# A change to a kernel

A Trainium2 kernel in Tile. Each change is traced through the code before it is run; then its result is given, and at the end why.

## The inputs

From the reference program:

~~~python
D_MODEL = 1024
BATCH = 1
SEQ = 2048
DEPTH = 1
GRID_W = 64
CTX_LEN = 256
D_MIX = D_MODEL
RET_DIM = 64
RET_WIDTH = D_MIX // 2
RET_HEADS = RET_WIDTH // RET_DIM
RWKV_DIM = 64
RWKV_WIDTH = D_MIX - RET_WIDTH
RWKV_HEADS = RWKV_WIDTH // RWKV_DIM
DECAY_LORA = 64
ICLR_LORA = 64
GATE_LORA = 128
CHUNK = 128
CONV_W = 3
N_EXPERTS = 16
EC_CAPACITY = 2
D_EXPERT = D_MODEL
ROPE_BASE = 10000.0
NORM_EPS = 1e-6
RWKV_GN_EPS = 64e-5
RET_COLS = 5 * RET_WIDTH
RWKV_SPLITS = (RWKV_WIDTH, RWKV_WIDTH, RWKV_WIDTH, DECAY_LORA, DECAY_LORA, ICLR_LORA, GATE_LORA, GATE_LORA)
RWKV_COLS = sum(RWKV_SPLITS)
D_IN = RET_COLS + RWKV_COLS
kernel_name = 'hybrid_retention_rwkv7_ecmoe_dit_layer'
_drawn_inputs = setup_inputs
def setup_inputs(seed: int = 0) -> dict:
    key = jax.random.key(seed)
    ks = jax.random.split(key, 24)
    nrm = lambda k, shape, s: s * jax.random.normal(k, shape, jnp.float32)
    L, D, W, E, F = DEPTH, D_MODEL, RWKV_WIDTH, N_EXPERTS, D_EXPERT
    return {
        'x': nrm(ks[0], (BATCH, SEQ, D), 1.0),
        'c': nrm(ks[1], (BATCH, D), 1.0),
        'ctx': nrm(ks[2], (BATCH, CTX_LEN, D), 1.0),
        'c_ctx': nrm(ks[3], (D,), 1.0),
        'w_mod': nrm(ks[4], (L, D, 6 * D), 0.5 * D ** -0.5),
        'b_mod': nrm(ks[5], (L, 6 * D), 0.02),
        'norm_gains': 1.0 + nrm(ks[6], (L, 4, D), 0.1),
        'w_in': nrm(ks[7], (L, D, D_IN), D ** -0.5),
        'rwkv_conv': jnp.array([0.3, 1.0, 0.3], jnp.float32)[None, :, None] + nrm(ks[8], (L, CONV_W, RWKV_COLS), 0.05),
        'rwkv_w0': jnp.linspace(-6.0, -1.0, W, dtype=jnp.float32) + nrm(ks[9], (L, 2, W), 0.1),
        'rwkv_w2': nrm(ks[10], (L, 2, DECAY_LORA, W), 0.5 * DECAY_LORA ** -0.5),
        'rwkv_a0': nrm(ks[11], (L, W), 0.1),
        'rwkv_a2': nrm(ks[12], (L, ICLR_LORA, W), 0.5 * ICLR_LORA ** -0.5),
        'rwkv_g2': nrm(ks[13], (L, 2, GATE_LORA, W), GATE_LORA ** -0.5),
        'rwkv_k_k': 0.85 + nrm(ks[14], (L, W), 0.05),
        'rwkv_k_a': 1.0 + nrm(ks[15], (L, W), 0.05),
        'rwkv_r_k': nrm(ks[16], (L, W), 0.1),
        'rwkv_lnx_w': 1.0 + nrm(ks[17], (L, W), 0.1),
        'rwkv_lnx_b': nrm(ks[18], (L, W), 0.02),
        'w_out': nrm(ks[19], (L, D_MIX, D), D_MIX ** -0.5),
        'w_router': nrm(ks[20], (L, D, E), D ** -0.5),
        'w_gate': nrm(ks[21], (L, E, D, F), D ** -0.5),
        'w_up': nrm(ks[22], (L, E, D, F), D ** -0.5),
        'w_down': nrm(ks[23], (L, E, F, D), F ** -0.5),
    }
def setup_inputs(seed=0):
    import zlib
    import numpy as np
    out = dict(_drawn_inputs(seed))
    spreads = {}
    factors = {'rwkv_lnx_b': 6.423}
    for name, (base, spread) in spreads.items():
        noise = np.random.default_rng([zlib.crc32(name.encode()), seed]).standard_normal(out[name].shape)
        drawn = base * np.exp(spread * noise) if base else spread * noise
        out[name] = __import__('jax').numpy.asarray(drawn.astype(out[name].dtype))
    for name, factor in factors.items():
        out[name] = (out[name] * factor).astype(out[name].dtype)
    return out
~~~

## The kernel

This version passes the check below. Parts that the changes do not touch are left out, as marked.

~~~python
from contextlib import ExitStack
import numpy as np
import concourse.bass as bass
import concourse.tile as tile
from concourse import mybir
from concourse._compat import with_exitstack
F32 = mybir.dt.float32
F32R = mybir.dt.float32r
BF16 = mybir.dt.bfloat16
I32 = mybir.dt.int32
AF = mybir.ActivationFunctionType
OP = mybir.AluOpType
AX = mybir.AxisListType
PSUM = bass.MemoryType.PSUM
D = 1024
T = 2048
TC = 256
HD = 64
W = 512
KT = 8
RET = 2560
# ... lines 22 to 24 left out
DECAY_RATE = float(np.exp(np.float32(-0.5)))
# ... lines 26 to 68 left out
def body(ctx: ExitStack, tc, a, out, scratch, stop=None, only=None):
    nc = tc.nc
    g = K()
    consts = ctx.enter_context(tc.tile_pool(name="consts", bufs=1))
    ident = consts.tile([128, 128], F32, name="ident")
# ... lines 74 to 78 left out
    w_in = a["w_in"].rearrange("l d n -> (l d) n")
# ... lines 80 to 87 left out
    def params():
        with tc.tile_pool(name="pp", bufs=2) as pool, tc.tile_pool(name="ppp", bufs=2, space=PSUM) as pps:
            raw = pool.tile([128, 128], F32, name="praw", bufs=1)
            nc.vector.memset(raw, 0.0)
            def rows(r0, src, n):
                nc.sync.dma_start(out=raw[r0:r0 + n, :], in_=src.rearrange("o (n c) -> (o n) c", c=128))
            conv = a["rwkv_conv"].rearrange("l t n -> (l t) n")
            for t in range(3):
                rows(P_CONV + 16 * t, conv[t:t + 1, 0:1664], 13)
                nc.sync.dma_start(out=raw[P_CONV + 16 * t + 13:P_CONV + 16 * t + 14, 0:64],
                                  in_=conv[t:t + 1, 1664:1728])
                rows(P_CONV + 16 * t + 14, conv[t:t + 1, 1728:1984], 2)
            w0 = a["rwkv_w0"].rearrange("l t n -> (l t) n")
            for t in range(2):
                rows(P_W0 + 4 * t, w0[t:t + 1, :], 4)
            for r0, name in ((P_A0, "rwkv_a0"), (P_KK, "rwkv_k_k"), (P_KA, "rwkv_k_a"), (P_RK, "rwkv_r_k")):
                rows(r0, a[name], 4)
            rows(P_G, gains[0:1, :], 8)
            rows(P_C, a["c"], 8)
            nc.sync.dma_start(out=raw[P_C + 8:P_C + 16, :], in_=a["c_ctx"].rearrange("(n c) -> n c", c=128))
            rows(P_B, b_mod[:, 0:2048], 16)
            pt = pps.tile([128, 128], F32, name="pt")
            nc.tensor.transpose(pt, raw, ident)
            nc.vector.tensor_copy(prm, pt[:, 0:P_N])
# ... lines 112 to 118 left out
            wv = w_mod.rearrange("(k p) n -> p k n", p=128)
            pm = pps.tile([128, 16, 2], F32, name="pm", bufs=1)
            for j in range(8):
                w = pool.tile([128, KT, 256], F32, name="wm", bufs=3)
                nc.sync.dma_start(out=w, in_=wv[:, :, 256 * j:256 * j + 256])
# ... lines 124 to 128 left out
            nc.vector.tensor_add(sh1, pm[:, 0:8, :], bb[:, 0:8, None].to_broadcast([128, 8, 2]))
            nc.vector.tensor_add(s1, pm[:, 8:16, :], bb[:, 8:16, None].to_broadcast([128, 8, 2]))
            nc.vector.tensor_scalar(s1, s1, 1.0, None, op0=OP.add)
            nc.vector.tensor_mul(s1, s1, prm[:, P_G:P_G + 8, None].to_broadcast([128, 8, 2]))
# ... lines 133 to 135 left out
    if not only:
        nc.vector.tensor_scalar(nk_k, prm[:, P_KK:P_KK + 4], -1.0, None, op0=OP.mult)
    ka1 = consts.tile([128, 4], F32, name="ka1")
    if not only:
        nc.vector.tensor_scalar(ka1, prm[:, P_KA:P_KA + 4], -1.0, 1.0, op0=OP.mult, op1=OP.add)
    eps1 = consts.tile([128, 1], F32, name="eps1")
    nc.vector.memset(eps1, EPS)
    NTOK = T + TC
    g.r, g.nkk, g.b, g.km = (scratch(n, [4, 128, NTOK]) for n in ("s_r", "s_nkk", "s_b", "s_km"))
    g.sf, g.sb = (scratch(n, [4, 128, NTOK]) for n in ("s_sf", "s_sb"))
# ... lines 146 to 151 stand in the diff
            nc.sync.dma_start(out=xt[r0:r0 + ap.shape[0], :], in_=ap)
        junk = pool.tile([128, D], F32, name="hjunk", bufs=1)
        ss = pool.tile([128, 1], F32, name="hss", bufs=6)
        nc.scalar.activation(junk[:n], xt[:n], AF.Square, accum_out=ss[:n])
        nc.scalar.activation(ss[:n], ss[:n], AF.Sqrt, scale=1.0 / D, bias=eps1[:n])
        nc.vector.reciprocal(ss[:n], ss[:n])
        nc.vector.tensor_scalar(xt[:n], xt[:n], ss[:n], None, op0=OP.mult)
        return xt
    def spread(pool, pps, tiles, n, s, hi, lo, c0):
        m = len(tiles) * n
        for k in range(KT):
            pt = pps.tile([128, 512], F32, name="ht", bufs=3)
            for i, xt in enumerate(tiles):
                nc.tensor.transpose(pt[:, i * n:(i + 1) * n], xt[:n, 128 * k:128 * k + 128], ident[:n, :n])
            h = pool.tile([128, 512], F32, name="hh", bufs=3)
            nc.scalar.activation(h[:, :m], pt[:, :m], AF.Identity, scale=s1[:, k, s:s + 1], bias=sh1[:, k, s:s + 1])
            nc.scalar.copy(out=hi[:, k, c0:c0 + m], in_=h[:, :m])
            nc.vector.tensor_sub(lo[:, k, c0:c0 + m], h[:, :m], hi[:, k, c0:c0 + m].bitcast(F32))
    def prep_halo():
        with tc.tile_pool(name="ph", bufs=1) as pool, tc.tile_pool(name="php", bufs=1, space=PSUM) as pps:
# ... lines 172 to 174 left out
        prep_halo()
    HALOS = {511: 0, 512: 1, 1535: 2, 1536: 3}
    def u_pass(segs):
        width = sum(n + 2 for _, _, n in segs)
        with ExitStack() as es:
            big = es.enter_context(tc.tile_pool(name="ub", bufs=1))
# ... lines 181 to 187 stand in the diff
                c0 = 0
                for s, t0, n in segs:
                    src = ctx_d if s else x_d
                    for tok, col in ((t0 - 1, c0), (t0 + n, c0 + 1 + n)):
                        for i, dst in enumerate((hi, lo)):
                            hv = zero if s or tok < 0 or tok >= T else halo[:, :, i, HALOS[tok]:HALOS[tok] + 1]
                            nc.vector.tensor_copy(dst[:, :, col:col + 1], hv.bitcast(F32))
                    for o in range(0, n, 512):
                        m = min(512, n - o)
                        xs = [normed(pool, src, 128, [(0, src[t0 + o + j:t0 + o + j + 128, :])])
                              for j in range(0, m, 128)]
# ... lines 199 to 208 stand in the diff
        wv = w_in.rearrange("(k p) n -> p k n", p=128)
        NP = len(pieces)
        ntok = sum(p[2] for p in pieces)
        offs = [sum(p[2] for p in pieces[:i]) for i in range(NP)]
        def weights(*cols):
            raw = wp.tile([128, KT, 256], F32, name="wraw")
            n = 0
            for c, m in cols:
                nc.sync.dma_start(out=raw[:, :, n:n + m], in_=wv[:, :, c:c + m])
                n += m
            h = wp.tile([128, KT, 256], F32R, name="whi")
            l = wp.tile([128, KT, 256], F32R, name="wlo")
            for k in range(0, KT, 4):
                nc.scalar.copy(out=h[:, k:k + 4, :n], in_=raw[:, k:k + 4, :n])
                nc.vector.tensor_sub(l[:, k:k + 4, :n], raw[:, k:k + 4, :n], h[:, k:k + 4, :n].bitcast(F32))
            return h, l
        def col_of(s, t0):
            return T + t0 if s else t0
        base_p = tp
        def conv(w, wc, m, pi, prow, dst):
            h, l = w
            s, t0, n, c0 = pieces[pi]
            for o in range(0, n, 256):
                ps = pps.tile([128, 258], F32, name="pu", bufs=3)
                cs_ = slice(c0 + o, c0 + o + 258)
                for k in range(KT):
                    for j, (x, y) in enumerate(((h, hi), (l, hi), (h, lo))):
# ... lines 236 to 239 left out
                t1 = base_p.tile([128, 256], F32, name="cv1", bufs=2)
                nc.scalar.activation(t1[:m], ps[:m, 1:257], AF.Copy, scale=w_[1])
                t2 = base_p.tile([128, 256], F32, name="cv2", bufs=2)
                nc.vector.scalar_tensor_tensor(t2[:m], ps[:m, 0:256], w_[0], t1[:m], op0=OP.mult, op1=OP.add)
                nc.vector.scalar_tensor_tensor(d, ps[:m, 2:258], w_[2], t2[:m], op0=OP.mult, op1=OP.add)
        iclr = tp.tile([128, 4, ntok], F32, name="iclr")
        sub = ExitStack()
        tp = sub.enter_context(tc.tile_pool(name="ul", bufs=1, reuse_waits="tile"))
        lw = tp.tile([128, 2, W], F32, name="lw")
# ... lines 249 to 251 left out
        g2 = tp.tile([128, 2, W], F32, name="g2")
        nc.sync.dma_start(out=g2, in_=a["rwkv_g2"].rearrange("l t r n -> r (l t) n"))
        wt = weights((RET + 1536, 128), (RET + 1664, 64))
        for pi, (s, t0, n, _) in enumerate(pieces):
            tw = tp.tile([128, 512], F32, name="tw", bufs=2)
# ... lines 257 to 260 left out
            for hp in range(4):
                cs_ = slice(128 * hp, 128 * hp + 128)
                for d, dst in enumerate((g.sf, g.sb)):
# ... lines 264 to 266 left out
                    sg = tp.tile([128, 512], F32, name="sg", bufs=3)
# ... lines 268 to 275 left out
        wt = weights((RET + 1728, 256))
        for pi, (s, t0, n, _) in enumerate(pieces):
            if s:
                continue
            for d in range(2):
                sg = tp.tile([128, 512], F32, name="sg", bufs=3)
                conv(wt, 128 * d, 128, pi, 14 + d, sg)
                nc.scalar.activation(sg[:, :n], sg[:, :n], AF.Sigmoid)
                for j in range(0, n, 128):
                    ps = pps.tile([128, 512], F32, name="pz", bufs=2)
                    nc.tensor.matmul(ps, sg[:, j:j + 128], g2[:, d, :], start=True, stop=True)
                    gt = tp.tile([128, 512], F32, name="gt", bufs=2)
                    nc.scalar.copy(out=gt, in_=ps)
                    nc.scalar.dma_start(out=g.g[d][t0 + j:t0 + j + 128, :], in_=gt)
        sub.close()
        sub = ExitStack()
        tp = sub.enter_context(tc.tile_pool(name="uk", bufs=1, reuse_waits="tile"))
# ... lines 293 to 295 left out
        for bi in range(0, 12, 2):
            wt = weights(*[(RET + base[nm] + 128 * hp, 128) for nm, hp in blocks[bi:bi + 2]])
            for j in range(2):
                nm, hp = blocks[bi + j]
                if nm == "k":
                    kms[hp] = tp.tile([128, ntok], F32, name="km", bufs=2)
                for pi, (s, t0, n, _) in enumerate(pieces):
                    if nm == "r" and s:
                        continue
                    c = col_of(s, t0)
                    cv = tp.tile([128, 512], F32, name="cv", bufs=2)
                    conv(wt, 128 * j, 128, pi, base[nm] // 128 + hp, cv)
                    km = kms[hp][:, offs[pi]:offs[pi] + n]
                    if nm == "k":
                        k_piece(cv[:, :n], iclr[:, hp, offs[pi]:offs[pi] + n], km, hp, c, n, tp, pps)
                    elif nm == "r":
                        nc.sync.dma_start(out=g.r[hp, :, c:c + n], in_=cv[:, :n])
                        rk = tp.tile([128, 512], F32, name="rk", bufs=2)
                        nc.vector.scalar_tensor_tensor(rk[:, :n], cv[:, :n], prm[:, P_RK + hp:P_RK + hp + 1], km,
                                                       op0=OP.mult, op1=OP.mult)
# ... lines 316 to 319 left out
                        nc.vector.tensor_copy(dots[:, t0 // 128:t0 // 128 + n // 128, 2 * hp:2 * hp + 2],
                                              ps[:, :n // 128, :])
                    else:
                        ps = pps.tile([128, 4, 128], F32, name="pz", bufs=2)
                        for i in range(n // 128):
                            nc.tensor.transpose(ps[:, i, :], cv[:, 128 * i:128 * i + 128], ident)
                        vt = tp.tile([128, 4, 128], F32, name="gt", bufs=2)
                        nc.scalar.copy(out=vt[:, :n // 128], in_=ps[:, :n // 128])
# ... lines 328 to 368 stand in the diff
        ps = pps.tile([128, 512], F32, name="pz", bufs=2)
        nc.tensor.matmul(ps[:, :n], blk, sq[:, :n], start=True, stop=True)
        rn = tp.tile([128, 512], F32, name="rn", bufs=2)
        nc.scalar.activation(rn[:, :n], ps[:, :n], AF.Sqrt)
        nc.vector.tensor_scalar(rn[:, :n], rn[:, :n], 1e-12, None, op0=OP.max)
        nc.vector.reciprocal(rn[:, :n], rn[:, :n])
        nk = tp.tile([128, 512], F32, name="nk", bufs=2)
        nc.vector.scalar_tensor_tensor(nk[:, :n], k, nk_k[:, hp:hp + 1], rn[:, :n], op0=OP.mult, op1=OP.mult)
        nc.sync.dma_start(out=g.nkk[hp, :, c:c + n], in_=nk[:, :n])
        b = tp.tile([128, 512], F32, name="b", bufs=2)
        nc.vector.scalar_tensor_tensor(b[:, :n], nk[:, :n], -1.0, ic, op0=OP.mult, op1=OP.mult)
        nc.sync.dma_start(out=g.b[hp, :, c:c + n], in_=b[:, :n])
        t = tp.tile([128, 512], F32, name="sq", bufs=2)
        nc.vector.tensor_scalar(t[:, :n], ic, prm[:, P_KA + hp:P_KA + hp + 1], ka1[:, hp:hp + 1],
                                op0=OP.mult, op1=OP.add)
        nc.gpsimd.tensor_mul(km, t[:, :n], k)
        nc.sync.dma_start(out=g.km[hp, :, c:c + n], in_=km)
# ... lines 386 to 390 left out
    C = 64
    NB = 256
    g.y = [scratch(n, [T, W]) for n in ("s_yf", "s_yb")]
    def rwkv():
        with ExitStack() as es:
            one = es.enter_context(tc.tile_pool(name="s1", bufs=1))
            two = es.enter_context(tc.tile_pool(name="s2", bufs=2))
            pps = es.enter_context(tc.tile_pool(name="sp", bufs=1, space=PSUM))
            sc = one.tile([128, 642], F32, name="scan")
            nc.sync.dma_start(out=sc, in_=a["c_scan"])
# ... lines 401 to 457 stand in the diff
                ab = one.tile([128, 2, 2, 8, C], F32, name="ab")
                st.rb = two.tile([128, 2, 2, 8, C], F32, name="rb")
                nz = 1 if is_ctx else 2
                for q in range(2):
                    for m in range(2):
                        for hh in range(2):
                            ps = pps.tile([128, 4, 128], F32, name="pA", bufs=2)
                            p = slice(64 * hh, 64 * hh + 64)
                            for s in range(4):
                                nc.tensor.matmul(ps[:, s, 0:64 * nz], bkv[p, s, m, q, :],
                                                 av[p, s, 2 * m + q, 0:nz, :], start=True, stop=True)
                            for z, dst in ((0, ab), (1, st.rb))[:nz]:
                                nc.vector.tensor_mul(dst[:, q, m, hh:8:2, :], ps[:, :, 64 * z:64 * z + 64],
# ... lines 471 to 487 stand in the diff
                        r0 = 64 * q + 32 * b2
                        src = ab[r0:r0 + 32, q].rearrange("p m h (y z t) -> p t y z (m h)", y=2, z=2)[:, :, b2]
                        src = rev(src)
                        nc.vector.transpose(out=xp[r0:r0 + 32].rearrange("p t j -> p (t j)"), in_=src)
                ma = one.tile([128, 16, 16], F32, name="ma")
                rj = (lambda x: x[:, :, ::-1]) if d else (lambda x: x)
                nc.vector.tensor_scalar(ma, rj(xp[:, :, 0:16]), half[:, 0:1], None, op0=OP.mult)
                nc.vector.scalar_tensor_tensor(ma, rj(xp[:, :, 16:32]), half[:, 1:2], ma, op0=OP.mult, op1=OP.add)
                dm = one.tile([128, 16, 16], F32, name="dm")
                nc.gpsimd.tensor_copy(dm, eye.rearrange("p (t j) -> p t j", j=16))
                for j in range(15):
                    tmp = one.tile([128, 256], F32, name="dtmp", bufs=2)
                    tv = tmp[:, 0:(15 - j) * (j + 1)].rearrange("p (t c) -> p t c", c=j + 1)
                    sh = [128, 15 - j, j + 1]
                    nc.gpsimd.tensor_mul(tv, ma[:, j + 1:16, j:j + 1].to_broadcast(sh),
                                         dm[:, j:j + 1, 0:j + 1].to_broadcast(sh))
                    nc.gpsimd.tensor_add(dm[:, j + 1:16, 0:j + 1], dm[:, j + 1:16, 0:j + 1], tv)
# ... lines 505 to 511 stand in the diff
                        for dst, view in ((Dt, "p z t j -> p t z j"), (Dn, "p z t j -> p j z t")):
                            o = dst[r0:r0 + 32].rearrange("p u (y z t) -> p t y z u", y=2, z=2)[:, :, b2]
                            i_ = dx[r0:r0 + 32].rearrange(view)
                            nc.vector.transpose(out=rev(o), in_=i_[:, :, :, ::-1] if d else i_)
                xn = one.tile([128, 16, C], F32, name="xn")
                for q in range(2):
                    p = slice(64 * q, 64 * q + 64)
                    nc.gpsimd.tensor_mul(xn[p], ab[p, q].rearrange("p m h t -> p (m h) t"),
                                         off[p, None, :].to_broadcast([64, 16, 64]))
                def units(fn, evac):
                    for m in range(2):
                        ps = pps.tile([128, 8, C], F32, name="pD", bufs=2)
# ... lines 524 to 527 left out
                H = [slice(0, 64), slice(64, 128)]
                qt = one.tile([128, 16, C], F32, name="qt")
                units(lambda ps, q, m, h: nc.tensor.matmul(ps[H[q], h, :], xn[H[q], 8 * m + h, :],
                                                           Dn[H[q], 8 * m + h, :], start=True, stop=True),
                      lambda ps, m: nc.scalar.copy(out=qt[:, 8 * m:8 * m + 8, :], in_=ps))
                y = Dt
                for it in range(3):
                    yn = one.tile([128, 16, C], F32, name="hy", bufs=2)
                    units(lambda ps, q, m, h: nc.tensor.matmul(ps[H[q], h, :], qt[H[q], 8 * m + h, :],
                                                               y[H[q], 8 * m + h, :], start=True, stop=True),
# ... lines 538 to 544 stand in the diff
                      lambda ps, m: nc.scalar.copy(out=f0[:, 8 * m:8 * m + 8, :], in_=ps))
                def put_u(ps, m):
                    for q in range(2):
# ... lines 548 to 554 stand in the diff
                        for s in range(4):
                            for hh in range(2):
                                nc.tensor.matmul(ps[H[hh], m, s, :], at[H[q], m, s, 64 * hh:64 * hh + 64],
                                                 y[H[q], 8 * m + 2 * s + hh, :], start=True, stop=True)
                    nc.scalar.copy(out=st.pt[:, q:4:2], in_=ps)
                return st
            pc = pps.tile([128, 3, 2, 4, C], F32, name="pC", bufs=1)
            def chain(st, store, last):
                d = st.d
                H = [slice(0, 64), slice(64, 128)]
                hc = lambda h: slice(64 * h, 64 * h + 64)
                by_hh = lambda x: x.rearrange("p (s h t) -> p h s t", h=2, t=C)
                pus, pys, pz = (pc[:, 0, 0], pc[:, 1, 0]), (pc[:, 1, 1], pc[:, 2, 0]), pc[:, 0, 1]
                o2 = (1, 0) if d else (0, 1)
                for m in o2:
                    for q in o2:
                        c = 2 * m + q
                        z = Z[d]
                        if z is not None:
                            for h in range(8):
                                s, hh = h // 2, h % 2
                                nc.tensor.matmul(pus[hh][H[q], s, :], st.pt[H[hh], c, s, :], z[H[hh], s, :],
                                                 start=True, stop=True)
                            for hh in range(2):
                                uv = by_hh(st.uv[H[q], q, m, :])[:, hh]
                                nc.vector.tensor_add(uv, pus[hh][H[q]], uv)
                        if not (last and c == (0 if d else 3)):
                            for h in range(8):
                                s, hh = h // 2, h % 2
                                nc.tensor.matmul(pz[H[hh], s, :], st.bkt[:, q, m, s, 64 * hh:64 * hh + 64],
                                                 st.uv[:, q, m, hc(h)], start=True, stop=True)
                            zn = one.tile([128, 4, C], F32, name=f"z{d}", bufs=3)
                            wb = st.w[:, :, c:c + 1].to_broadcast([128, 4, C])
                            if z is None:
                                nc.vector.tensor_mul(zn, pz, wb)
                            else:
                                zt = one.tile([128, 4, C], F32, name="zt", bufs=2)
                                nc.vector.tensor_add(zt, pz, z)
                                nc.vector.tensor_mul(zn, zt, wb)
                            Z[d] = zn
                        if not st.ctx:
                            for h in range(8):
                                s, hh = h // 2, h % 2
                                o = pys[hh][H[q], s, :]
                                nc.tensor.matmul(o, st.r[H[hh], s, c, :], z[H[hh], s, :], start=True, stop=False)
# ... lines 600 to 606 stand in the diff
            jobs = []
            for i in range(9):
                for d in range(2):
                    if i == 0:
                        t0, col = T, T
                        y0 = None
                    else:
                        t0 = col = NB * (8 - i) if d else NB * (i - 1)
# ... lines 615 to 623 stand in the diff
        return
    g.mod = scratch("s_mod", [4, D])
    def mod_rows():
        with tc.tile_pool(name="mr", bufs=2) as pool, tc.tile_pool(name="mrp", bufs=1, space=PSUM) as pps:
            ones = pool.tile([128, 1], F32, name="ones", bufs=1)
            nc.vector.memset(ones, 1.0)
            for j in range(4):
                acc = pool.tile([128, D], F32, name="macc")
                for k in range(KT):
                    w = pool.tile([128, D], F32, name="mw", bufs=3)
                    nc.sync.dma_start(out=w, in_=w_mod[128 * k:128 * k + 128, 2048 + D * j:2048 + D * j + D])
                    if k == 0:
                        nc.gpsimd.tensor_scalar(acc, w, g.cs[:, k:k + 1], None, op0=OP.mult)
                    else:
                        t = pool.tile([128, D], F32, name="mt")
                        nc.gpsimd.tensor_scalar(t, w, g.cs[:, k:k + 1], None, op0=OP.mult)
                        nc.gpsimd.tensor_add(acc, acc, t)
                row = pool.tile([1, D], F32, name="mrow")
                bm = pool.tile([1, D], F32, name="mb")
                nc.sync.dma_start(out=bm, in_=b_mod[:, 2048 + D * j:2048 + D * j + D])
# ... lines 644 to 648 left out
    if only and only != "s":
        csl = consts.tile([128, KT], F32, name="csil")
        raw = consts.tile([8, 128], F32, name="craw")
        nc.sync.dma_start(out=raw, in_=a["c"].rearrange("o (n c) -> (o n) c", c=128))
        with tc.tile_pool(name="dbg", bufs=1, space=PSUM) as pps:
            pt = pps.tile([128, 8], F32, name="dbgp")
            nc.tensor.transpose(pt, raw, ident[:8, :8])
            nc.scalar.activation(csl, pt, AF.Sigmoid)
            nc.vector.tensor_mul(csl, csl, pt)
        g.cs = csl
        d_ = scratch("s_dots", [128, 128])
# ... lines 660 to 663 left out
    g.x1, g.h2 = scratch("s_x1", [T, D]), scratch("s_h2", [T, D])
    NT = T // 128
    logits = consts.tile([128, NT, 16], F32, name="logits")
    def bcast(ap, n):
        return bass.AP(tensor=ap.tensor, offset=ap.offset, ap=[[0, 128], [1, n]])
    def out_phase():
        with ExitStack() as es:
            one = es.enter_context(tc.tile_pool(name="o1", bufs=1))
            two = es.enter_context(tc.tile_pool(name="o2", bufs=2))
            pps = es.enter_context(tc.tile_pool(name="op", bufs=1, space=PSUM))
            H = [slice(0, 64), slice(64, 128)]
# ... lines 675 to 685 left out
            rows = {}
            for name, src in (("gt", g.mod[0:1, :]), ("sh2", g.mod[1:2, :]), ("sc2", g.mod[2:3, :]),
                              ("gpm", gains[1:2, :]), ("gpf", gains[2:3, :])):
                rows[name] = (two.tile([128, D], F32, name="lat") if name[0] == "g" and name != "gt" else
                              one.tile([128, D], F32, name="row_" + name))
                nc.sync.dma_start(out=rows[name], in_=bcast(src, D))
            for name, src in (("lnw", a["rwkv_lnx_w"]), ("lnb", a["rwkv_lnx_b"])):
                rows[name] = one.tile([128, W], F32, name="row_" + name)
# ... lines 694 to 699 left out
            wh = one.tile([128, KT, D], F32R, name="woh")
            wl = one.tile([128, KT, D], F32R, name="wol")
            for k in range(KT):
                raw = two.tile([128, D], F32, name="lat")
# ... lines 704 to 706 left out
            def kv(S, k, v, d, name, bufs):
# ... lines 708 to 736 left out
            for i in range(NT):
                r0 = 128 * i
                u = two.tile([128, RET], F32, name="ret")
# ... lines 740 to 753 left out
                    ps = pps.tile([128, 4, 128], F32, name="pt", bufs=1)
# ... lines 755 to 765 left out
                    ps = pps.tile([128, 4, 128], F32, name="ps", bufs=2)
# ... lines 767 to 770 left out
                for d in range(2):
                    S = Sb[i] if d else Sf
                    py = pps.tile([128, 2, 512], F32, name="py", bufs=1)
# ... lines 774 to 825 left out
                    ps = pps.tile([128, 4, 128], F32, name="pt", bufs=1)
# ... lines 827 to 853 left out
                hT = one.tile([128, KT, 128], F32, name="junk")
                for j in range(2):
                    ps = pps.tile([128, 4, 128], F32, name="pt", bufs=1)
# ... lines 857 to 874 left out
    CAP = 256
    def moe_phase():
        with ExitStack() as es:
# ... lines 878 to 881 left out
            with tc.tile_pool(name="tk", bufs=1) as one, tc.tile_pool(name="tkp", bufs=1, space=PSUM) as pps:
# ... lines 883 to 900 left out
                    ps = pps.tile([16, 4, 128], F32, name="pr", bufs=2)
# ... lines 902 to 944 left out
                cum = one.tile([128, 256], F32, name="tcum")
# ... lines 946 to 957 left out
                    ps = pps.tile([128, 128], F32, name="pr", bufs=2)
# ... lines 959 to 961 left out
    def experts(es, aux, pos, slots):
        wp = es.enter_context(tc.tile_pool(name="ew", bufs=4))
        hp_ = es.enter_context(tc.tile_pool(name="eh", bufs=5))
        two = es.enter_context(tc.tile_pool(name="e2", bufs=2))
        pps = es.enter_context(tc.tile_pool(name="ep", bufs=1, space=PSUM))
# ... lines 967 to 969 left out
        def split(src, shape):
            raw = wp.tile([128, 2048], F32, name="ewr")
# ... lines 972 to 980 left out
        def choose(e):
# ... lines 982 to 987 left out
            st.hi = two.tile([128, KT, CAP], F32R, name="xh")
            st.lo = two.tile([128, KT, CAP], F32R, name="xl")
# ... lines 990 to 1017 left out
        st = choose(0)
        for e in range(E_):
            hh = two.tile([128, KT, CAP], F32R, name="hh", bufs=1)
            hl = two.tile([128, KT, CAP], F32R, name="hl", bufs=1)
            for j in range(4):
                wg = split(gate_w[:, e, :, 256 * j:256 * j + 256], (KT, 256))
                wu = split(up_w[:, e, :, 256 * j:256 * j + 256], (KT, 256))
                for i in range(2):
# ... lines 1026 to 1029 left out
                    sg = two.tile([128, CAP], F32, name="sg")
                    nc.scalar.activation(sg, pg, AF.Silu)
                    pu = pps.tile([128, CAP], F32, name="pu", bufs=2)
# ... lines 1033 to 1058 left out
    def final():
        with tc.tile_pool(name="fp", bufs=4) as pool, tc.tile_pool(name="f1", bufs=1) as one:
# ... lines 1061 to 1084 left out
def kernel(**inputs):
# ... lines 1086 to 1089 left out
    for name in INS:
        arr = np.ascontiguousarray(inputs[name])
        arrays[f"in_{name}_dram"] = arr
        args[name] = nc.dram_tensor(f"in_{name}_dram", arr.shape, mybir.dt.from_np(arr.dtype),
                                    kind="ExternalInput").ap()
    for name, arr in CONSTS.items():
        arrays[f"const_{name}_dram"] = arr
        args["c_" + name] = nc.dram_tensor(f"const_{name}_dram", arr.shape, mybir.dt.from_np(arr.dtype),
                                           kind="ExternalInput").ap()
# ... lines 1099 to 1105 left out
~~~

## The check

Each version is built for the chip and then run in the instruction-level simulator with its race detector on. The run must end, and the outputs must be finite and agree with the reference within bounds. A version can fail by a data race, a semaphore race, a deadlock, NaN or inf, wrong values, a read of memory that it has not written, or a refusal by the build. The simulator fills memory that was never written with NaN and refuses most reads of bytes that still belong to an earlier tile. Tile gives a tile its slot at its first write; tiles of one tag take their slots in the order in which the code first writes them, while other ready work may be reordered; a deadlock over slots is found when the kernel is built. The race detector takes semaphore waits and drains, with what follows from them, as order. Queue order serves between TensorE's matmuls and transposes, except in the row-tile case below; on another engine it does not order a compute instruction's write after an earlier compute instruction's read, whatever the distance. It also counts as data races, when nothing orders them, two engines on one PSUM bank and 32-partition quadrant, reads included; two matmuls from different row tiles of one tiling mode into one bank and quadrant; and two Pool instructions in which different Q7 cores both read or both write the same 16 partitions, the cores being counted from each operand's start partition. A wait on an engine's compute instruction covers its earlier compute instructions. Most reads of SBUF or PSUM bytes last written under another tensor's name are refused, padding included.

## Change 1, to the kernel above

~~~diff
--- before.py
+++ after.py
@@ -146,6 +146,7 @@
     g.v = scratch("s_v", [NTOK, W])
     g.g = [scratch(n, [T, W]) for n in ("s_gf", "s_gb")]
     g.ret = scratch("s_ret", [NTOK, RET])
+    g.hT = scratch("s_hT", [NTOK // 128, 128, 2, KT, 128], F32R)
     def normed(pool, src, n, rows):
         xt = pool.tile([128, D], F32, name="hx", bufs=6)
         for r0, ap in rows:
@@ -181,7 +182,6 @@
             hi = big.tile([128, KT, width], F32R, name="hi")
             lo = big.tile([128, KT, width], F32R, name="lo")
             pieces = []
-            tiles = []
             with tc.tile_pool(name="uh", bufs=1) as pool, tc.tile_pool(name="uhp", bufs=1, space=PSUM) as pps:
                 zero = pool.tile([128, KT, 1], F32, name="zero")
                 nc.vector.memset(zero, 0.0)
@@ -199,10 +199,13 @@
                         spread(pool, pps, xs, 128, s, hi, lo, c0 + 1 + o)
                         pieces.append((s, t0 + o, m, c0 + o))
                         for j in range(0, m, 128):
-                            tiles.append((s, t0 + o + j, c0 + o + j + 1))
+                            n_ = ((T if s else 0) + t0 + o + j) // 128
+                            cj = c0 + o + j + 1
+                            for i, x in enumerate((hi, lo)):
+                                nc.gpsimd.dma_start(out=g.hT[n_, :, i], in_=x[:, :, cj:cj + 128])
                     c0 += n + 2
-            u_cols(es, hi, lo, pieces, tiles)
-    def u_cols(es, hi, lo, pieces, tiles):
+            u_cols(es, hi, lo, pieces)
+    def u_cols(es, hi, lo, pieces):
         wp = es.enter_context(tc.tile_pool(name="uw", bufs=2))
         tp = es.enter_context(tc.tile_pool(name="ut", bufs=1))
         pps = es.enter_context(tc.tile_pool(name="up", bufs=1, space=PSUM))
@@ -328,41 +331,6 @@
                         nc.scalar.dma_start(out=g.v[c:c + n, 128 * hp:128 * hp + 128].rearrange(
                             "(i p) c -> p i c", p=128), in_=vt[:, :n // 128])
         sub.close()
-        sub = ExitStack()
-        tp = sub.enter_context(tc.tile_pool(name="ur", bufs=1, reuse_waits="tile"))
-        rope = tp.tile([128, T // 128, 128], F32, name="rope")
-        nc.sync.dma_start(out=rope, in_=a["c_rope"])
-        for j in range(10):
-            wt = weights((256 * j, 256))
-            kind = "qkvgg"[j // 2]
-            for s, t0, c0 in tiles:
-                if s and kind not in "kv":
-                    continue
-                ps = pps.tile([128, 256], F32, name="pu", bufs=3)
-                for k in range(KT):
-                    for i, (x, y) in enumerate(((hi, wt[0]), (hi, wt[1]), (lo, wt[0]))):
-                        nc.tensor.matmul(ps, x[:, k, c0:c0 + 128], y[:, k, :],
-                                         start=(k == 0 and i == 0), stop=(k == KT - 1 and i == 2))
-                u = tp.tile([128, 256], F32, name="u", bufs=3)
-                if kind in "qk" and not s:
-                    i = t0 // 128
-                    p4 = ps.rearrange("p (h z d) -> p h z d", h=4, z=2)
-                    t1 = tp.tile([128, 4, 2, 32], F32, name="rp1", bufs=2)
-                    cosb = rope[:, i, None, 0:64].to_broadcast([128, 4, 64])
-                    nc.vector.tensor_mul(t1.rearrange("p h z d -> p h (z d)"),
-                                         ps.rearrange("p (h d) -> p h d", h=4), cosb)
-                    t2 = tp.tile([128, 4, 2, 32], F32, name="rp2", bufs=2)
-                    for z in range(2):
-                        nc.vector.tensor_mul(t2[:, :, z, :], p4[:, :, 1 - z, :],
-                                             rope[:, i, None, 64 + 32 * z:96 + 32 * z].to_broadcast([128, 4, 32]))
-                    nc.gpsimd.tensor_add(u, t1.rearrange("p h z d -> p (h z d)"), t2.rearrange("p h z d -> p (h z d)"))
-                elif kind == "g":
-                    nc.scalar.activation(u, ps, AF.Silu)
-                else:
-                    nc.scalar.copy(out=u, in_=ps)
-                c = col_of(s, t0)
-                nc.sync.dma_start(out=g.ret[c:c + 128, 256 * j:256 * j + 256], in_=u)
-        sub.close()
     def k_piece(k, ic, km, hp, c, n, tp, pps):
         sq = tp.tile([128, 512], F32, name="sq", bufs=2)
         nc.scalar.activation(sq[:, :n], k, AF.Square, scale=prm[:, P_KK + hp:P_KK + hp + 1])
@@ -401,57 +369,51 @@
             masks = [sc[:, 0:128], sc[:, 128:256]]
             offs = [sc[:, 256:320], sc[:, 320:384]]
             half, eye = sc[:, 384:386], sc[:, 386:642]
-            start = one.tile([128, 1024], F32, name="start")
+            start = one.tile([128, 512], F32, name="start")
             nc.vector.memset(start, 1.0)
             nc.vector.memset(start.rearrange("p (n t) -> p n t", t=C)[:, :, 0:1], 0.0)
-            DD = []
-            for i in range(2):
-                pair = []
-                for n in ("D", "Dt"):
-                    t = one.tile([128, 16, 64], F32, name=f"{n}{i}")
-                    nc.gpsimd.memset(t, 0.0)
-                    pair.append(t)
-                DD.append(pair)
+            Dn, Dt = (one.tile([128, 16, 64], F32, name=n) for n in ("D", "Dt"))
+            nc.gpsimd.memset(Dn, 0.0)
+            nc.gpsimd.memset(Dt, 0.0)
             Z = [None, None]
-            def pre(n, d, col, rows, is_ctx):
+            def pre(d, col, rows, is_ctx):
                 st = K()
                 mask, off = masks[d], offs[d]
                 rev = (lambda x: x[:, ::-1]) if d else (lambda x: x)
                 e_all, e_before, e_end = ((slice(0, 64), slice(1, 65), 0) if d else (slice(1, 65), slice(0, 64), 64))
                 st.d, st.ctx = d, is_ctx
-                def load(name, src):
-                    x = one.tile([128, 4, NB], F32, name="l" + name)
-                    nc.sync.dma_start(out=x, in_=src[:, :, col:col + NB].rearrange("h p t -> p h t"))
-                    return x.rearrange("p h t -> p (h t)")
-                sg = load("s", (g.sf, g.sb)[d])
-                nk, b, km = load("n", g.nkk), load("b", g.b), load("k", g.km)
-                st.uv = two.tile([128, 2, 2, W], F32, name="uv")
-                for q in range(2):
-                    for m in range(2):
-                        c = 2 * m + q
-                        nc.sync.dma_start(out=st.uv[64 * (1 - q):64 * (1 - q) + 64, q, m, :],
-                                          in_=rows[64 * c:64 * c + 64, :])
-                cum = one.tile([128, 1024], F32, name="cum")
-                nc.vector.tensor_tensor_scan(rev(cum), start, rev(sg), 0.0, OP.mult, OP.add)
+                def load(src, x):
+                    nc.sync.dma_start(out=x.rearrange("p (h t) -> p h t", h=4),
+                                      in_=src[:, :, col:col + NB].rearrange("h p t -> p h t"))
+                    return x
+                def new(name):
+                    return one.tile([128, 1024], F32, name=name)
+                sg = load((g.sf, g.sb)[d], new("ls"))
+                ar = two.tile([128, 2, 1024], F32, name="ar")
+                load(g.nkk, ar[:, 0])
+                b, km = load(g.b, new("lb")), load(g.km, new("lk"))
+                if not is_ctx:
+                    load(g.r, ar[:, 1])
+                cum = new("cum")
+                for i in range(2):
+                    h5 = slice(512 * i, 512 * i + 512)
+                    nc.vector.tensor_tensor_scan(rev(cum[:, h5]), start, rev(sg[:, h5]), 0.0, OP.mult, OP.add)
                 e = one.tile([128, 16, 65], F32, name="e")
                 nc.vector.memset(e[:, :, 64 - e_end:65 - e_end], 1.0)
                 cv = cum.rearrange("p (n t) -> p n t", t=C)
                 nc.scalar.activation(e[:, :, e_all], cv, AF.Exp, scale=-DECAY_RATE)
-                e3 = one.tile([128, 16, C], F32, name="e3")
-                nc.scalar.activation(e3, cv, AF.Exp, scale=DECAY_RATE)
+                nc.scalar.activation(cv, cv, AF.Exp, scale=DECAY_RATE)
                 st.w = two.tile([128, 4, 4], F32, name="w")
                 nc.vector.tensor_copy(st.w.rearrange("p s c -> p (s c)"), e[:, :, e_end])
                 v16 = lambda x: x.rearrange("p (n t) -> p n t", t=C)
-                ar = two.tile([128, 2, 16, C], F32, name="ar")
-                nc.vector.tensor_mul(ar[:, 0], v16(nk), e[:, :, e_before])
+                nc.vector.tensor_mul(v16(ar[:, 0]), v16(ar[:, 0]), e[:, :, e_before])
                 if not is_ctx:
-                    r = load("r", g.r)
-                    nc.gpsimd.tensor_mul(ar[:, 1], v16(r), e[:, :, e_all])
-                st.r = ar[:, 1].rearrange("p (s c) t -> p s c t", c=4)
-                av = ar.rearrange("p z (s c) t -> p s c z t", c=4)
+                    nc.gpsimd.tensor_mul(v16(ar[:, 1]), v16(ar[:, 1]), e[:, :, e_all])
+                st.r = ar[:, 1].rearrange("p (s c t) -> p s c t", c=4, t=C)
+                av = ar.rearrange("p z (s c t) -> p s c z t", c=4, t=C)
                 bk = one.tile([128, 8, 4, C], F32, name="bk")
                 v4 = lambda x: x.rearrange("p (n z t) -> p n z t", z=2, t=C)
-                e34 = e3.rearrange("p (n z) t -> p n z t", z=2)
+                e34 = v4(cum)
                 nc.vector.tensor_mul(bk[:, :, 0:4:3, :], v4(b), e34)
                 nc.gpsimd.tensor_mul(bk[:, :, 1:3, :], v4(km), e34)
                 bkv = bk.rearrange("p (s m) (q y) t -> p s m q (y t)", m=2, q=2)
@@ -471,17 +433,10 @@
                                                      mask[:, None, 64 * z:64 * z + 64].to_broadcast([128, 4, 64]))
                 at = one.tile([128, 2, 4, 128], F32, name="at")
                 for m in range(2):
-                    ps = pps.tile([128, 4, 128], F32, name="pt", bufs=1)
+                    ps = pps.tile([128, 4, 128], F32, name="pD", bufs=2)
                     for s in range(4):
                         nc.tensor.transpose(ps[:, s, :], av[:, s, 2 * m:2 * m + 2, 0, :], ident)
                     nc.scalar.copy(out=at[:, m], in_=ps)
-                st.bkt = two.tile([128, 2, 2, 4, 128], F32, name="bkt")
-                for q in range(2):
-                    for m in range(2):
-                        ps = pps.tile([128, 4, 128], F32, name="pt", bufs=1)
-                        for s in range(4):
-                            nc.tensor.transpose(ps[:, s, :], bkv[:, s, m, q, :], ident)
-                        nc.scalar.copy(out=st.bkt[:, q, m], in_=ps)
                 xp = one.tile([128, 16, 32], F32, name="xp")
                 for q in range(2):
                     for b2 in range(2):
@@ -505,7 +460,6 @@
                 dx = one.tile([128, 2, 16, 16], F32, name="dx")
                 for i in range(2):
                     nc.vector.tensor_scalar(dx[:, i], dm, half[:, i:i + 1], None, op0=OP.mult)
-                Dn, Dt = DD[n % 2]
                 for q in range(2):
                     for b2 in range(2):
                         r0 = 64 * q + 32 * b2
@@ -538,7 +492,20 @@
                           lambda ps, m: nc.vector.tensor_add(yn[:, 8 * m:8 * m + 8, :], ps,
                                                              Dt[:, 8 * m:8 * m + 8, :]))
                     y = yn
-                f0 = one.tile([128, 16, C], F32, name="f0")
+                st.bkt = one.tile([128, 2, 2, 4, 128], F32, name="bkt")
+                for q in range(2):
+                    for m in range(2):
+                        ps = pps.tile([128, 4, 128], F32, name="pD", bufs=2)
+                        for s in range(4):
+                            nc.tensor.transpose(ps[:, s, :], bkv[:, s, m, q, :], ident)
+                        nc.scalar.copy(out=st.bkt[:, q, m], in_=ps)
+                st.uv = one.tile([128, 2, 2, W], F32, name="uv")
+                for q in range(2):
+                    for m in range(2):
+                        c = 2 * m + q
+                        nc.sync.dma_start(out=st.uv[64 * (1 - q):64 * (1 - q) + 64, q, m, :],
+                                          in_=rows[64 * c:64 * c + 64, :])
+                f0 = one.tile([128, 16, C], F32, name="qt")
                 hc = lambda h: slice(64 * h, 64 * h + 64)
                 units(lambda ps, q, m, h: nc.tensor.matmul(ps[H[q], h, :], ab[H[1 - q], q, m, h, :],
                                                            st.uv[H[1 - q], q, m, hc(h)], start=True, stop=True),
@@ -548,7 +515,7 @@
                         nc.scalar.copy(out=st.uv[H[q], q, m, :], in_=ps[H[q]].rearrange("p h t -> p (h t)"))
                 units(lambda ps, q, m, h: nc.tensor.matmul(ps[H[q], h, :], y[H[q], 8 * m + h, :],
                                                            f0[H[q], 8 * m + h, :], start=True, stop=True), put_u)
-                st.pt = two.tile([128, 4, 4, C], F32, name="ptt")
+                st.pt = one.tile([128, 4, 4, C], F32, name="ptt")
                 for q in range(2):
                     ps = pps.tile([128, 2, 4, C], F32, name="pD", bufs=2)
                     for m in range(2):
@@ -600,7 +567,7 @@
                                 nc.tensor.matmul(o, st.rb[:, q, m, h, :], st.uv[:, q, m, hc(h)],
                                                  start=False, stop=True)
                     if not st.ctx:
-                        yo = one.tile([128, W], F32, name="yo", bufs=3)
+                        yo = one.tile([128, W], F32, name="yo", bufs=2)
                         for hh in range(2):
                             nc.scalar.copy(out=by_hh(yo)[:, hh], in_=pys[hh])
                         nc.sync.dma_start(out=store[128 * m:128 * m + 128, :], in_=yo)
@@ -615,9 +582,63 @@
                         y0 = g.y[d][t0:t0 + NB, :]
                     rows = g.v[t0:t0 + NB, :]
                     jobs.append((d, col, rows, y0, i == 0, i == 8))
-            for n, (d, col, rows, y0, is_ctx, last) in enumerate(jobs):
-                st = pre(n, d, col, rows, is_ctx)
-                chain(st, y0, last)
+            fill = ret_columns(es)
+            share = -(-FILL // len(jobs))
+            prev = None
+            for d, col, rows, y0, is_ctx, last in jobs + [(None,) * 6]:
+                with tc.high_priority(offset=100000):
+                    if prev:
+                        chain(*prev)
+                    prev = None
+                    if d is not None:
+                        prev = (pre(d, col, rows, is_ctx), y0, last)
+                for _ in range(share):
+                    next(fill, None)
+            for _ in fill:
+                pass
+    FILL = 3 * 16 + 2 * 18
+    def ret_columns(es):
+        wp = es.enter_context(tc.tile_pool(name="rw", bufs=KT))
+        pool = es.enter_context(tc.tile_pool(name="rp", bufs=2))
+        pps = es.enter_context(tc.tile_pool(name="rps", bufs=1, space=PSUM))
+        wv = w_in.rearrange("(k p) n -> p k n", p=128)
+        for j, kind in enumerate("qkvgg"):
+            wh, wl = [], []
+            for k in range(KT):
+                raw = pool.tile([128, W], F32, name="wraw")
+                nc.sync.dma_start(out=raw, in_=wv[:, k, W * j:W * j + W])
+                wh.append(wp.tile([128, W], F32R, name="rwh"))
+                wl.append(wp.tile([128, W], F32R, name="rwl"))
+                nc.scalar.copy(out=wh[k], in_=raw)
+                nc.vector.tensor_sub(wl[k], raw, wh[k].bitcast(F32))
+            for i in range(18 if kind in "kv" else 16):
+                h = pool.tile([128, 2, KT, 128], F32R, name="rh")
+                nc.gpsimd.dma_start(out=h, in_=g.hT[i])
+                rope = None
+                if kind in "qk" and i < 16:
+                    rope = pool.tile([128, 128], F32, name="rope")
+                    nc.sync.dma_start(out=rope, in_=a["c_rope"][:, i, :])
+                ps = pps.tile([128, W], F32, name="pr", bufs=1)
+                for k in range(KT):
+                    for z, (x, y) in enumerate(((0, wh), (0, wl), (1, wh))):
+                        nc.tensor.matmul(ps, h[:, x, k, :], y[k], start=(k == 0 and z == 0),
+                                         stop=(k == KT - 1 and z == 2))
+                u = pool.tile([128, W], F32, name="ru")
+                if rope is not None:
+                    p4 = ps.rearrange("p (h z d) -> p h z d", h=8, z=2)
+                    t = pool.tile([128, 8, 2, 32], F32, name="rt", bufs=1)
+                    for z in range(2):
+                        nc.vector.tensor_mul(t[:, :, z, :], p4[:, :, 1 - z, :],
+                                             rope[:, None, 64 + 32 * z:96 + 32 * z].to_broadcast([128, 8, 32]))
+                    nc.vector.tensor_mul(u.rearrange("p (h d) -> p h d", h=8), ps.rearrange("p (h d) -> p h d", h=8),
+                                         rope[:, None, 0:64].to_broadcast([128, 8, 64]))
+                    nc.gpsimd.tensor_add(u, u, t.rearrange("p h z d -> p (h z d)"))
+                elif kind == "g":
+                    nc.scalar.activation(u, ps, AF.Silu)
+                else:
+                    nc.scalar.copy(out=u, in_=ps)
+                nc.sync.dma_start(out=g.ret[128 * i:128 * i + 128, W * j:W * j + W], in_=u)
+                yield
     if not only or only == "s":
         rwkv()
     if stop == "s":
~~~

### Trace

1. Inventory, in diff order.
 - New DRAM scratch `g.hT` [18,128,2,8,128] F32R.
 - `u_pass` stores hi/lo blocks by `nc.gpsimd.dma_start`; list `tiles` goes, and `u_cols` loses that argument.
 - The "ur" retention block goes.
 - `rwkv`: `start` is 512 wide, there is one Dn/Dt pair, loads go into `ar`, the scan runs in two halves, and exp is done in place in `cum`.
 - PSUM tag "pt" becomes "pD"; `bkt` and `uv` move later and, with `ptt`, become single; `f0` takes tag "qt"; `yo` has 2 buffers.
 - The job loop puts chain and pre under `high_priority` and pulls from generator `ret_columns` (pools rw, rp, rps).

2. hT indices. For s=0, t0+o+j = 0, 128, ..., 1920 give `n_` = 0..15; for context, (2048+0)//128 = 16 and then 17. Column `cj = c0 + o + j + 1` equals the old tuple's third field. Source x[:, :, cj:cj+128] is [128,8,128], as is `g.hT[n_, :, i]`. The reader uses i = 0..15 or 0..17 and writes rows 128*i, so context lands at 2048 and 2176 as before. Every block is written before `rwkv()`, under one name.

3. Are F32R transfers legal? The Trainium skill's DMA page says a float32r destination always casts, and that casts belong to GpSimd issue only. Both hT transfers are on `nc.gpsimd`. hi and lo are already rounded, so a second rounding changes nothing. The third argument of `scratch` meets a definition in omitted lines; no printed line refutes it.

4. What went with the removed "ur" block? It only read hi/lo and wrote `g.ret`. The same `g.ret` columns are now written by `ret_columns`: W*j for j=0..4 covers 0..2559, with kinds q,k,v,g,g, matching the old "qkvgg"[j//2] at 256 width. Context rows get k and v only, as before.

5. Scan halves. `start` has zeros at every 64th column, 8 groups in 512. Each half starts at a group edge with initial 0.0. In reverse, element 511 meets start[0]=0, then 447 meets start[64]=0. The groups are independent, so values equal the 1024-wide scan.

6. `cum` in place. ACT writes `e[:, :, e_all]` from cv, then writes cv from cv. The sign −rate reader comes first in code, and the tracked dependency holds it. `e34 = v4(cum)` is [128,8,2,64], matching v4(b) and bk[:, :, 0:4:3]. No later line wants the raw sum.

7. `ar`. Slot size is 2*1024*4 = 8192 bytes. ar[:,0] is loaded, then multiplied by e_before in place. ar[:,1] is loaded only when not context. Does a context job read unwritten ar[:,1]? `av[p, s, 2*m+q, 0:nz, :]` has nz=1, `at` takes z index 0, and the `st.r` matmul stands under `if not st.ctx`. That closes it. The split (s c t) gives 4*4*64=1024, the old layout.

8. Dn/Dt. The old `DD[n % 2]` had n%2 equal to d, so each direction owned a pair. Could backward leave residue in forward's pair? The output view is `"p u (y z t) -> p t y z u"` at y=b2, with t 16, z 2, u 16: the whole 32-column strip for rows r0..r0+31. `rev` flips only t, so the footprint is identical for both directions. dx supplies zeros for the other z half. All footprint bytes are rewritten and the rest stay at the memset zero. Reads of Dt by the `yn` adds and matmuls precede the next job's transpose in code, on a tracked tile.

9. PSUM. pA 2, pD 2, and pC 3*2*4*64*4 = 6144 bytes = 3 banks; pr is [128,512] F32 = 1. Total 8 of 8. The two moved transpose groups use [128,4,128] = 2048 bytes, the size of the [128,8,64] pD tile.

10. Single slots. Code order is pre(0), fill, chain(0), pre(1). In pre(1), uv, bkt and ptt are first written after chain(0)'s reads in code. Could the pD slots cycle? A bkt evacuation in pre(1) waits for chain(0), which, beside what pre(0) left in `st`, uses only pC, z, zt and yo. Nothing there wants pD, so no loop forms. `qt`: its last read is it=2's matmuls, and f0's first write follows; f0's producers read ab and uv, not a later qt. `bkv` stays alive until the moved transposes, before the next bk write.

11. pC under new interleaving. pus[1] and pys[0] share bank 1 from different row tiles. The add reading pus[1] lies between them; same-bank accesses of two engines are serialized within the tensor, so pys[0] waits for that DVE read, and that read waits for the pus matmul. Fill matmuls go only to bank pr with K=128.

12. Fill count. 16+18+18+16+16 = 84 = FILL. share = ceil(84/18) = 5; 19 trips offer 95, and `next(fill, None)` absorbs the surplus. Trip 19 has d None: it runs chain(17) and leaves prev None. First trip: prev None skips chain, then pre(0). rwh/rwl have 8 slots for 8 tiles per j; j+1's tile k waits only for j's matmuls, already emitted. rh, wraw and ru have 2 each and are consumed in order.

13. Late pool opening. The rw pools open at the first `next`, after s1 tiles exist, and s1 later gains z, zt and yo. `base_p.tile(... name="cv1")` in `u_cols` likewise grows an outer pool while "ul" is open, in code that builds.

14. SBUF bytes. s1: scan 2568, start 2048, D/Dt 8192, ls/lb/lk 12288, cum 4096, e 4160, bk 8192, ab 8192, at 4096, xp 2048, ma+dm 2048, dtmp 2048, dx 2048, xn 4096, qt 4096, hy 8192, bkt 8192, uv 8192, ptt 4096, z 6144, zt 2048, yo 4096 = 111176. s2: ar 16384, rb 16384, w 128 = 32896. rw 32768. rp: wraw 4096, rh 16384, rope 1024, ru 4096, rt 2048 = 27648. The sum is 204488. The skill's roughly 208 KiB leaves about 8,300 for consts. Visible ones: ident 512, logits 1024, small vectors; others are in omitted lines, likely near 4 KiB together. The total cannot be completed, but it appears to fit.

15. Fill operands. Vector `tensor_mul` has one PSUM input (ps or p4) and SBUF rope. The Pool add uses u and t, both in SBUF and starting at partition 0, so the cores match partitions. Rotation: t[z] = p4[1−z]*rope[64+32z..], u = ps*cos + t, the old formula with 8 heads. `wh[k].bitcast(F32)` on a whole tile resembles `hv.bitcast` with hv = zero. Matmul: lhsT [128,128], rhs [128,512], F32R both; start at k=0,z=0 and stop at k=7,z=2; the group is alone in its bank.

16. Weighing. No certain fault was found. The riskiest new access is the shared Dn/Dt pair, closed by the direction-independent strip footprint. Remaining risk lies in SBUF space with unseen consts, the `scratch` signature and the priority call. The forecast is a pass.

Verdict before the run: it passes the check (chance of passing: 80 in 100).

### Result

The version passed the check.

## Why change 1 passed

A near version produced NaN or inf:

~~~text
NonfiniteError: s_ret_270 has 327680 nan elements, 100%
~~~

From that version to this one:

~~~diff
--- before.py
+++ after.py
@@ -434,5 +434,5 @@
                 at = one.tile([128, 2, 4, 128], F32, name="at")
                 for m in range(2):
-                    ps = pps.tile([128, 4, 128], F32, name="pt", bufs=1)
+                    ps = pps.tile([128, 4, 128], F32, name="pD", bufs=2)
                     for s in range(4):
                         nc.tensor.transpose(ps[:, s, :], av[:, s, 2 * m:2 * m + 2, 0, :], ident)
@@ -496,5 +496,5 @@
                 for q in range(2):
                     for m in range(2):
-                        ps = pps.tile([128, 4, 128], F32, name="pt", bufs=1)
+                        ps = pps.tile([128, 4, 128], F32, name="pD", bufs=2)
                         for s in range(4):
                             nc.tensor.transpose(ps[:, s, :], bkv[:, s, m, q, :], ident)
@@ -583,11 +583,61 @@
                     rows = g.v[t0:t0 + NB, :]
                     jobs.append((d, col, rows, y0, i == 0, i == 8))
+            fill = ret_columns(es)
+            share = -(-FILL // len(jobs))
             prev = None
             for d, col, rows, y0, is_ctx, last in jobs + [(None,) * 6]:
-                if prev:
-                    chain(*prev)
-                prev = None
-                if d is not None:
-                    prev = (pre(d, col, rows, is_ctx), y0, last)
+                with tc.high_priority(offset=100000):
+                    if prev:
+                        chain(*prev)
+                    prev = None
+                    if d is not None:
+                        prev = (pre(d, col, rows, is_ctx), y0, last)
+                for _ in range(share):
+                    next(fill, None)
+            for _ in fill:
+                pass
+    FILL = 3 * 16 + 2 * 18
+    def ret_columns(es):
+        wp = es.enter_context(tc.tile_pool(name="rw", bufs=KT))
+        pool = es.enter_context(tc.tile_pool(name="rp", bufs=2))
+        pps = es.enter_context(tc.tile_pool(name="rps", bufs=1, space=PSUM))
+        wv = w_in.rearrange("(k p) n -> p k n", p=128)
+        for j, kind in enumerate("qkvgg"):
+            wh, wl = [], []
+            for k in range(KT):
+                raw = pool.tile([128, W], F32, name="wraw")
+                nc.sync.dma_start(out=raw, in_=wv[:, k, W * j:W * j + W])
+                wh.append(wp.tile([128, W], F32R, name="rwh"))
+                wl.append(wp.tile([128, W], F32R, name="rwl"))
+                nc.scalar.copy(out=wh[k], in_=raw)
+                nc.vector.tensor_sub(wl[k], raw, wh[k].bitcast(F32))
+            for i in range(18 if kind in "kv" else 16):
+                h = pool.tile([128, 2, KT, 128], F32R, name="rh")
+                nc.gpsimd.dma_start(out=h, in_=g.hT[i])
+                rope = None
+                if kind in "qk" and i < 16:
+                    rope = pool.tile([128, 128], F32, name="rope")
+                    nc.sync.dma_start(out=rope, in_=a["c_rope"][:, i, :])
+                ps = pps.tile([128, W], F32, name="pr", bufs=1)
+                for k in range(KT):
+                    for z, (x, y) in enumerate(((0, wh), (0, wl), (1, wh))):
+                        nc.tensor.matmul(ps, h[:, x, k, :], y[k], start=(k == 0 and z == 0),
+                                         stop=(k == KT - 1 and z == 2))
+                u = pool.tile([128, W], F32, name="ru")
+                if rope is not None:
+                    p4 = ps.rearrange("p (h z d) -> p h z d", h=8, z=2)
+                    t = pool.tile([128, 8, 2, 32], F32, name="rt", bufs=1)
+                    for z in range(2):
+                        nc.vector.tensor_mul(t[:, :, z, :], p4[:, :, 1 - z, :],
+                                             rope[:, None, 64 + 32 * z:96 + 32 * z].to_broadcast([128, 8, 32]))
+                    nc.vector.tensor_mul(u.rearrange("p (h d) -> p h d", h=8), ps.rearrange("p (h d) -> p h d", h=8),
+                                         rope[:, None, 0:64].to_broadcast([128, 8, 64]))
+                    nc.gpsimd.tensor_add(u, u, t.rearrange("p h z d -> p (h z d)"))
+                elif kind == "g":
+                    nc.scalar.activation(u, ps, AF.Silu)
+                else:
+                    nc.scalar.copy(out=u, in_=ps)
+                nc.sync.dma_start(out=g.ret[128 * i:128 * i + 128, W * j:W * j + W], in_=u)
+                yield
     if not only or only == "s":
         rwkv()
~~~

The easiest place to break is the hand-over of `g.ret`. The change deletes the "ur" block, which filled it inside `u_cols`. In its place, `ret_columns` must write every row and column that is read.

The near version shows what happens otherwise. It already lacks the old block and does not yet have `ret_columns`. Its message, `s_ret_270 has 327680 nan elements, 100%`, fits 128 × 2560: one full 128-row tile that nothing wrote. It was likely read through the `[128, RET]` tile `u` in `out_phase`. The rule comes from the check: memory that was never written is NaN.

Here `nc.sync.dma_start(out=g.ret[128 * i:128 * i + 128, W * j:W * j + W], in_=u)` fills it. Five j of 512 columns make 2560. The row tiles number 16, 18, 18, 16 and 16, which is 84 in all. Nineteen trips of 5 offer 95 steps, and `for _ in fill` would drain any rest. Context rows get only k and v, as the removed code gave them.

The added tag `pr` needs a PSUM bank. Before, pA 2, pD 2, pC 3 and pt 1 took all 8, so moving the transposes from `pt` to `pD` frees the one that `pr` takes. The skill's PSUM page gives the 8 banks. A version with both `pt` and `pr` was not run.

On a chip. No chip run of this version is shown, and a pass in the simulator leaves that open.

The trace in hindsight. The forecast was right. Step 4 decided it by matching the new `g.ret` writes to the removed ones. Step 12 showed that all 84 run, and step 9 recounted to 8 banks.

Step 4 is false in "It only read hi/lo and wrote `g.ret`": the block also loaded `a["c_rope"]` and called `weights`. `ret_columns` loads both anew.

Step 14's sum recounts to 204488, with about 8,300 left. Its "likely near 4 KiB" for the remaining consts was a guess over left-out lines. Step 3 left the `scratch` signature open, and step 8 rested on unprinted `half` values. The pass settles that the pools fit, that `scratch` takes the dtype, and that the `high_priority` order builds.

To carry over. When a producer of a DRAM scratch is moved to another phase or into a generator, check that its new writes cover every row and column that is read, that the generator is driven to its end, and that its added PSUM tag still fits in the 8 banks.
